# A change to a kernel

A Trainium2 kernel in raw Bass. Each change is traced through the code before it is run; then its result is given, and at the end why.

## The inputs

From the reference program:

~~~python
D_MODEL = 1024
BATCH = 1
SEQ = 256
DEPTH = 2
HEAD_DIM = 64
CONV_CH = 256
CONV_K = 31
SC_CH = 256
SC_K = 3
SWA_Q_HEADS = 4
SWA_KV_HEADS = 2
WINDOW = 128
BLOCK = 128
FOX_HEADS = 4
N_BUCKETS = 32
MAX_DISTANCE = 128
D_FF = 2816
N_BRANCH = 4
EPS = 1e-6
NEG_INF = -1e30
SWA_COLS = (SWA_Q_HEADS + 2 * SWA_KV_HEADS) * HEAD_DIM
FOX_COLS = 3 * FOX_HEADS * HEAD_DIM + FOX_HEADS
_SIZES = (CONV_CH, CONV_CH,
          SC_CH, SC_CH, SC_CH,
          SWA_Q_HEADS * HEAD_DIM, SWA_KV_HEADS * HEAD_DIM, SWA_KV_HEADS * HEAD_DIM,
          FOX_HEADS * HEAD_DIM, FOX_HEADS * HEAD_DIM, FOX_HEADS * HEAD_DIM, FOX_HEADS,
          N_BRANCH * D_MODEL)
SPLITS = tuple(int(s) for s in np.cumsum(_SIZES)[:-1])
IN_COLS = int(sum(_SIZES))
DEPTH_2 = 4
N_MIXERS = 3
MEM_LEN = 256
DA_HEADS = 8
DA_QK_DIM = 64
DA_V_DIM = 2 * DA_QK_DIM
Q_BLOCK = 128
REL_BUCKETS = 32
REL_MAX_DIST = 128
HG_EXPAND = 128
HG_HEADS = D_MODEL // HG_EXPAND
HG_V_DIM = D_MODEL // HG_HEADS
def setup_inputs(seed=0):
    out = dict(first_inputs(seed))
    for name, value in second_inputs(seed + 1).items():
        if name != "x":
            out[name + "_2"] = value
    return out
def setup_inputs(seed=0):
    import zlib
    import numpy as np
    out = dict(_drawn_inputs(seed))
    spreads = {}
    factors = {'conf_ln_b': 3.394,
     'swa_q_norm': 5.982,
     'swa_k_norm': 6.171,
     'swa_sink': 3.17,
     'fox_q_norm': 4.54,
     'fox_k_norm': 4.076,
     'norm_cross_2': 8.0,
     'norm_ffn_2': 3.164,
     'norm_mem_2': 8.0,
     'norm_final_2': 2.804,
     'da_lk1_2': 4.837,
     'da_lk2_2': 8.0,
     'da_subln_2': 4.53,
     'hg_lower_bounds_2': 6.729,
     'hg_onorm_2': 7.809,
     'sg_vnorm_2': 8.0}
    for name, (base, spread) in spreads.items():
        noise = np.random.default_rng([zlib.crc32(name.encode()), seed]).standard_normal(out[name].shape)
        drawn = base * np.exp(spread * noise) if base else spread * noise
        out[name] = __import__('jax').numpy.asarray(drawn.astype(out[name].dtype))
    for name, factor in factors.items():
        out[name] = (out[name] * factor).astype(out[name].dtype)
    return out
~~~

## The kernel

This version passes the check below. Parts that the changes do not touch are left out, as marked.

~~~python
import math
import numpy as np
import concourse.bass as bass
from concourse import mybir
F32 = mybir.dt.float32
F32R = mybir.dt.float32r
I32 = mybir.dt.int32
ALU = mybir.AluOpType
ACT = mybir.ActivationFunctionType
AX = mybir.AxisListType
P = 128
T = 256
TB = T // P
D = 1024
KD = D // P
DFF = 2816
FP = DFF // 256
UW = 2048
RING = 5
# ... lines 20 to 22 left out
CK, SK = 31, 3
NB = 32
PERIOD = 384
EPS = 1e-6
NEG = -1e30
# ... lines 28 to 34 left out
UNITS = L1 * (2 * 3 * FP + 34) + sum({"diff": 16, "hgrn": 20, "sgu": 12}[m] + 16 + 3 * FP for m in MIXERS)
# ... lines 36 to 53 left out
PCOL, NPAR = param_columns()
# ... lines 55 to 57 left out
def shape_constants():
# ... lines 59 to 82 left out
    for n, last in enumerate((128, 256)):
        row = np.where((dist >= 0) & (dist < last), bucket, NB)
        hot[row, n * PERIOD + np.arange(PERIOD)] = 1.0
    return c, hot
def build(nc, w_units, params_d, consts_d, hot_d, rel_d, x_d, mem_d, ws_d, bs_d, out_d,
          table_d, units=UNITS, stop_after=None):
# ... lines 89 to 95 left out
    raw = sb("raw", RING * UW)
    wl = sb("wl", RING * UW, F32R, offset=at[0] - 4 * RING * UW)
    wh = sb("wh", RING * UW, F32R)
    x = sb("x", KD * T)
    acts_at = at[0]
    ah = sb("ah", KD * T, F32R)
    al = sb("al", KD * T, F32R)
# ... lines 103 to 105 left out
    par = sb("par", NPAR)
# ... lines 107 to 117 left out
    def w(name, first, width, dt=F32):
# ... lines 119 to 124 left out
    sp = w("sp", 1088, 2 * (SK - 1 + T))
# ... lines 126 to 160 left out
    onehot = w("onehot", 10480, 2 * PERIOD)
    rel = w("rel", 11248, 16)
    trow = w("trow", 11264, 2 * PERIOD)
    def chunks(t, n=KD):
        return t[:, 0:n * T].rearrange("p (c t) -> p c t", c=n)
    def pcol(name, c=0, width=1, rows=P):
        first, size = PCOL[name]
        assert c + width <= size
        return par[0:rows, first + c:first + c + width]
    def ccol(name):
        first, size = CCOL[name]
        return con[:, first:first + size]
    ident = ccol("ident")
    G = [nc.alloc_psum_tensor(f"G{i}", [P, 512], F32) for i in range(4)]
    S = [nc.alloc_psum_tensor(f"S{i}", [P, 1024], F32) for i in range(2)]
    sem = {}
    def semaphore(name):
        sem[name] = nc.alloc_semaphore(name)
        return sem[name]
    raw_landed = [semaphore(f"raw_landed{i}") for i in range(RING)]
    high_ready = semaphore("high_ready")
# ... lines 182 to 187 stand in the diff
    memory_in = semaphore("memory_in")
    ones_ready = semaphore("ones_ready")
# ... lines 190 to 199 left out
    acts_ready = semaphore("acts_ready")
# ... lines 201 to 219 left out
    mixed_in = semaphore("mixed_in")
    vec_to_pe = semaphore("vec_to_pe")
    pe_to_vec = semaphore("pe_to_vec")
# ... lines 223 to 225 left out
    table_out = semaphore("table_out")
    bias_in = semaphore("bias_in")
    trow_ready = semaphore("trow_ready")
# ... lines 229 to 233 left out
    class Seen:
        def __init__(self):
            self.taken, self.given, self.last = {}, {}, None
        def next(self, s, k=1):
            self.taken[s.name] = self.taken.get(s.name, 0) + k
            return self.taken[s.name]
        def one(self, s):
            self.given[s.name] = self.given.get(s.name, 0) + 1
            self.last = s
            return 1
        def sofar(self, s):
            return self.given[s.name]
        def latest(self):
            return self.last, self.given[self.last.name]
# ... lines 248 to 262 left out
    def groups_cross():
        return [dict(nk=T, turn=range(4)) for g in range(2)]
# ... lines 265 to 278 stand in the diff
                    sp.wait_ge(unit_done, RING * i + (j + 1 - RING))
                    sp.dma_start(raw[:, j * UW:(j + 1) * UW], w_units[i * RING + j, :, :])\
                        .then_inc(raw_landed[j], 16)
            for c2 in range(KD // 2):
                sp.wait_ge(result, c2 + 1)
                sp.dma_start(out_d[:, 512 * c2:512 * (c2 + 1)], full[:, 512 * c2:512 * (c2 + 1)])\
                    .then_inc(stored, 16)
            sp.wait_ge(stored, 16 * (KD // 2))
        @block.gpsimd
        def _(pool):
            def low(n, j):
                pool.wait_ge(high_ready, n + 1)
# ... lines 291 to 297 stand in the diff
        def _(pe):
            c = Seen()
            unit = [0]
            gbank, sbank = [0], [0]
            expect = {}
            gfree, sfree = {}, {}
            def bank(ring, nxt, free, by, signals=1):
# ... lines 305 to 308 left out
                expect[by.name] = expect.get(by.name, 0) + signals
                free[k] = (by, expect[by.name])
                return ring[k % len(ring)]
            def g_bank(by):
                return bank(G, gbank, gfree, by)
            def s_bank(by, signals=1):
                return bank(S, sbank, sfree, by, signals)
            def g_bank_until(by, count):
                k = gbank[0]
                gbank[0] += 1
                if k - len(G) in gfree:
                    pe.wait_ge(*gfree[k - len(G)])
                gfree[k] = (by, count)
                return G[k % len(G)]
            def wcut(t, j, first, width):
                return t[:, j * UW + first:j * UW + first + width]
# ... lines 325 to 330 left out
            def features(out, j, xh, xl, fcs=2, col=256):
                for fc in range(fcs):
                    for k in range(KD):
                        parts = [(wcut(wh, j, k * 256 + fc * P, P), wcut(wl, j, k * 256 + fc * P, P),
# ... lines 335 to 344 stand in the diff
                        ins = product(out[:, fc * 256:fc * 256 + T], parts, k == 0 and fc == 0, k == KD - 1,
                                      skip_group_check=True)
                return ins
            def tokens_by_input(out, j, xh, xl, acts):
                for k in range(KD):
                    if k % 2 == 0:
                        pe.wait_ge(acts, c.next(acts))
                    for tb in range(TB):
                        a = k * T + tb * P
                        parts = [(xh[:, a:a + P], xl[:, a:a + P], wcut(wh, j, k * 256, 256), wcut(wl, j, k * 256, 256))]
# ... lines 355 to 357 left out
            def tokens(out, j, xh, xl, first=0, width=256, base=0):
                for tb in range(TB):
                    parts = [(xh[:, k * T + tb * P:k * T + tb * P + P], xl[:, k * T + tb * P:k * T + tb * P + P],
                              wcut(wh, j, k * 256 + first, width), wcut(wl, j, k * 256 + first, width))
# ... lines 362 to 364 left out
            def projection(count, by, xh, xl, acts=None, kind="features"):
                for u in range(count):
                    j = unit[0] % RING
                    out = g_bank(by)
                    pe.wait_ge(low_ready, unit[0] + 1)
                    first = acts if u == 0 else None
                    if kind == "features" and first is not None:
                        ins = features_by_input(out, j, xh, xl, first)
                    elif kind == "features":
                        ins = features(out, j, xh, xl)
                    elif first is not None:
                        ins = tokens_by_input(out, j, xh, xl, first)
                    else:
                        ins = tokens(out, j, xh, xl)
# ... lines 379 to 388 left out
            def keep_warm(n):
                k = gbank[0]
                if k - len(G) in gfree:
                    pe.wait_ge(*gfree[k - len(G)])
                for _ in range(n):
                    pe.matmul(G[k % len(G)][:, 0:P], ones[:, 0:P], ones[:, 0:P], start=True, stop=True)
# ... lines 395 to 411 left out
            def ffn(memory=False):
                n0 = unit[0]
                s0, v0 = expect.get("silu_ready", 0), c.taken.get("gated_ready", 0)
                g0 = gbank[0]
# ... lines 416 to 424 stand in the diff
                for u in range(2 * FP):
                    if u < 4:
                        free = gfree.get(g0 + u - 4)
                    else:
                        free = (silu_ready, s0 + u // 2 - 1) if u % 2 == 0 else (gated_ready, v0 + u // 2 - 1)
# ... lines 430 to 435 stand in the diff
                unit[0] += 2 * FP
                gbank[0] += 2 * FP
                expect["silu_ready"] = s0 + FP
                for k in range(4):
                    u = 2 * FP - 4 + k
# ... lines 441 to 446 stand in the diff
                    pe.wait_ge(gated_ready, u + (r0 + 1))
                    pe.wait_ge(low_ready, n + 1)
                    for kt in range(2):
                        for dc in range(KD):
                            out = y[dc // 4][:, (dc % 4) * T:(dc % 4 + 1) * T]
                            parts = [(wcut(wh, j, kt * D + dc * P, P), wcut(wl, j, kt * D + dc * P, P),
                                      gh[:, src + kt * T:src + kt * T + T],
                                      gl[:, src + kt * T:src + kt * T + T])]
                            ins = product(out, parts, first and kt == 0 and dc % 2 == 0,
                                          last and kt == 1, skip_group_check=True)
                    ins.then_inc(unit_done, 1)
                for u in range(FP - 2):
                    down((n1 + u) % RING, u, n1 + u, u * 512, u == 0, False)
                pe.wait_ge(gated_ready, r0 + FP)
                pe.wait_ge(low_ready, n1 + FP)
                for pair in range(KD // 2):
                    for u in (FP - 2, FP - 1):
                        j = (n1 + u) % RING
                        for dc in (2 * pair, 2 * pair + 1):
                            out = y[dc // 4][:, (dc % 4) * T:(dc % 4 + 1) * T]
                            parts = [(wcut(wh, j, kt * D + dc * P, P), wcut(wl, j, kt * D + dc * P, P),
# ... lines 468 to 503 left out
            def head_norm(src):
# ... lines 505 to 513 left out
                for half in range(2):
                    out = s_bank(copied)
                    for k in range(4):
                        hot = ident[0:KD, 4 * half + k:4 * half + k + 1].to_broadcast([KD, P])
                        ins = pe.matmul(out[:, k * T:(k + 1) * T], hot, root[0:KD, 0:T], start=True, stop=True)
                    ins.then_inc(pe_to_vec, 1)
# ... lines 520 to 528 left out
            def mix1(l):
                projection(1, copied, ah, al, acts_ready)
                projection(1, act_out, ah, al)
# ... lines 532 to 534 left out
                for k in range(KD):
                    ins = pe.matmul(out[0:4, 0:T], sp[:, 4 * k:4 * k + 4], x[:, k * T:(k + 1) * T],
                                    start=k == 0, stop=k == KD - 1)
                ins.then_inc(pe_to_vec, 1)
                projection(4, copied, ah, al)
                keys, both = g_bank(copied), g_bank(copied)
                pe.wait_ge(low_ready, unit[0] + 1)
                j = unit[0] % RING
                features(keys, j, ah, al, fcs=1)
                tokens(both, j, ah, al).then_inc(unit_done, 1)
# ... lines 545 to 547 left out
                def branch_part(k):
# ... lines 549 to 553 left out
                    pe.wait_ge(low_ready, unit[0] + 1)
                    j = unit[0] % RING
                    pe.wait_ge(acts_ready, c.next(acts_ready))
# ... lines 557 to 577 left out
                for first, last in ((0, 4), (4, 7)):
# ... lines 579 to 584 left out
                    ins.then_inc(pe_to_vec, 1)
# ... lines 586 to 629 left out
            def diff(i):
# ... lines 631 to 679 left out
                pe.matmul(out[:, 0:2], ones[0:HD, 0:P], small[0:HD, 16:18], start=True, stop=True)\
                    .then_inc(pe_to_vec, 1)
                projection(2, copied, ah, al)
                projection(2, copied, ah, al, kind="tokens")
                for p in range(4):
# ... lines 685 to 697 left out
                    if p < 2:
                        projection(1, copied, ah, al)
# ... lines 700 to 702 left out
                projection(4, x_ready, oh, ol, acts_ready)
            def hgrn(i):
                projection(2, copied, ah, al, acts_ready)
                row_sums()
                projection(2, copied, ah, al)
                projection(4, act_out, ah, al)
                projection(4, mem_copied, mh, ml)
                projection(4, copied, ah, al, kind="tokens")
                projection(4, act_out, ah, al)
# ... lines 712 to 717 left out
                ins.then_inc(pe_to_vec, 1)
                keep_warm(WARM["gating"])
                for _ in LEVELS:
                    pe.wait_ge(vec_to_pe, c.next(vec_to_pe))
                    for half in range(2):
# ... lines 723 to 727 left out
                        ins.then_inc(pe_to_vec, 1)
                    keep_warm(WARM["level"])
                pe.wait_ge(vec_to_pe, c.next(vec_to_pe))
                for half in range(2):
# ... lines 732 to 742 left out
                    ins.then_inc(pe_to_vec, 1)
                head_norm(he)
                projection(4, x_ready, hoh, hol, acts_ready)
            def sgu(i):
                projection(2, act_out, ah, al, acts_ready, kind="tokens")
                row_sums()
                projection(2, act_out, ah, al, kind="tokens")
                projection(4, act_out, ah, al)
                projection(2, mem_copied, mh, ml)
                pe.wait_ge(vec_to_pe, c.next(vec_to_pe))
                for n in range(2):
# ... lines 754 to 757 left out
                    ins.then_inc(pe_to_vec, 1)
                projection(2, mem_copied, mh, ml)
                projection(4, x_ready, soh, sol, acts_ready)
            def cross(i):
                projection(2, copied, ah, al, acts_ready)
                row_sums()
                projection(2, copied, ah, al)
# ... lines 765 to 786 left out
                cuts = c.taken[acts_ready.name]
                for half in range(2):
                    for g in range(2):
                        if half == 0:
                            pe.wait_ge(turned_in, c.next(turned_in, TB))
                        out = g_bank(mixed_in) if g == 0 else g_bank_until(acts_ready, cuts + 2 * half + 2)
                        for n in range(4):
                            f = 4 * half + n
                            ins = pv(out[:, n * P:(n + 1) * P],
                                     lambda b: vc[:, b * D + f * P:b * D + (f + 1) * P],
# ... lines 797 to 810 stand in the diff
                if kind != "ffn" and not consts[0]:
                    pe.wait_ge(consts_in, 16)
# ... lines 813 to 817 left out
        def _(act):
            c = Seen()
            unit = [0]
# ... lines 821 to 827 stand in the diff
            def s_next():
                sbank[0] += 1
                return S[(sbank[0] - 1) % len(S)]
            def high(n, j, turn):
                act.wait_ge(raw_landed[j], 16 * turn + 16)
                act.activation(wh[:, j * UW:(j + 1) * UW], raw[:, j * UW:(j + 1) * UW], ACT.Copy)\
                    .then_inc(high_ready, 1)
            def step(k=1):
                for _ in range(k):
# ... lines 837 to 839 left out
                    elif n < units:
                        high(n, n % RING, n // RING)
# ... lines 842 to 852 left out
            def first_high(n):
                act.wait_ge(raw_landed[n], 16)
                act.activation(wh[:, n * UW:(n + 1) * UW], raw[:, n * UW:(n + 1) * UW], ACT.Copy)\
                    .then_inc(high_ready, 1)
            def cut_input(gain):
                if inputs_read[0]:
                    act.wait_ge(unit_done, inputs_read[0])
                for k in range(KD // 2):
                    act.wait_ge(x_ready, c.next(x_ready))
                    for q in (2 * k, 2 * k + 1):
# ... lines 863 to 874 stand in the diff
                    act.activation(to, x[:, k * 512:(k + 1) * 512], ACT.Square)\
                        .then_inc(input_squared, c.one(input_squared))
                if not unit[0]:
                    for n in range(2, LEAD):
                        first_high(n)
                if unit[0] + LEAD < units:
                    high(unit[0] + LEAD, (unit[0] + LEAD) % RING, (unit[0] + LEAD) // RING)
# ... lines 882 to 901 left out
            def cut(dst=ah, pairs=range(KD // 2), src=full):
                for k in pairs:
                    act.wait_ge(full_ready, c.next(full_ready))
                    act.activation(dst[:, k * 512:(k + 1) * 512], src[:, k * 512:(k + 1) * 512],
                                          ACT.Copy).then_inc(acts_high, c.one(acts_high))
# ... lines 907 to 917 left out
            def passed(count):
                step(count)
                gbank[0] += count
            def copy_memory(n, u, values=False):
                act.wait_ge(unit_done, n + 1)
                bank = g_next()
                if values:
                    to = vc[:, :].rearrange("p (b n) -> p b n", b=2)[:, :, u * 256:(u + 1) * 256]
                    ins = act.activation(to, bank[:, :].rearrange("p (b n) -> p b n", b=2), ACT.Copy)
                else:
                    ins = act.activation(kc[:, u * 512:(u + 1) * 512], bank[:, :], ACT.Copy)
# ... lines 929 to 932 left out
            def out_units():
                owed[0] = KD // 2
                gbank[0] += KD // 2
            def ffn(gain, memory=False):
                cut_input(gain)
                if memory:
                    act.dma_start(memx[:, :], mem_d).then_inc(memory_in, 16)
# ... lines 940 to 947 stand in the diff
                    if u:
                        high(n + LEAD, (n0 + u + LEAD) % RING, turn_a)
                    act.wait_ge(scaled, p + (m0 + 1))
                    if wait:
                        act.wait_ge(gated, p + (v0 - 1))
                    s = (u // 2) % 2
# ... lines 954 to 959 stand in the diff
                    if memory and u == 8:
                        act.wait_ge(memory_in, 16)
# ... lines 962 to 971 left out
                gbank[0] += 2 * FP
                c.next(gated, FP)
                c.next(scaled, FP)
                sbank[0] += 2
# ... lines 976 to 978 left out
            def exps(groups, sink=None, scale=1.0):
                def exp(g):
# ... lines 981 to 990 left out
                        ins = act.activation(small[:, half + 12:half + 16], small[:, half + 12:half + 16],
                                             ACT.Exp)
# ... lines 993 to 999 stand in the diff
                    act.dma_start(to[:, h * T:(h + 1) * T], rows[:, 0:T]).then_inc(bias_in, 16)
            def mix1(l):
# ... lines 1002 to 1006 left out
                short = S[sbank[0] % len(S)][:, 512:1024]
# ... lines 1008 to 1017 left out
                act.activation(bh[:, 512:1024], short, ACT.Copy).then_inc(acts_high, c.one(acts_high))
# ... lines 1019 to 1022 left out
                gbank[0] += 1
# ... lines 1024 to 1030 left out
                def branch_part(k):
                    step()
                    if PARTS[k % 5] == "out":
                        sbank[0] += 2
# ... lines 1035 to 1039 left out
                def cut_gated(u):
                    act.wait_ge(full_ready, c.next(full_ready))
                    act.activation(bh[:, u * 512:(u + 1) * 512], gates[12 + u][:, :], ACT.Copy)\
# ... lines 1043 to 1045 left out
                sbank[0] += 1
# ... lines 1047 to 1051 left out
                sbank[0] += 2
                branch_part(4)
                shaped = S[sbank[0] % len(S)][:, 512:1024]
# ... lines 1055 to 1061 left out
                act.activation(bh[:, 0:512], shaped, ACT.Copy).then_inc(acts_high, c.one(acts_high))
# ... lines 1063 to 1069 left out
                for g, spec in enumerate(groups_mix1()):
# ... lines 1071 to 1073 left out
                    gbank[0] += spec["nk"] // P + 1
# ... lines 1075 to 1142 left out
            def cross(i):
# ... lines 1144 to 1153 left out
                gbank[0] += 2 * TB
                oh3 = chunks(oh)
                for half in range(2):
                    for g in range(2):
                        bank = g_next()
                        act.wait_ge(heads_out, c.next(heads_out))
                        act.activation(oh3[:, 4 * half:4 * half + 4, g * P:(g + 1) * P],
                                       bank[:, :].rearrange("p (c t) -> p c t", c=4), ACT.Copy)\
                            .then_inc(acts_high, c.one(acts_high))
                out_units()
            def hgrn(i):
# ... lines 1165 to 1190 left out
                sbank[0] += 1
# ... lines 1192 to 1197 left out
                sbank[0] += 2 * len(LEVELS) + 2
# ... lines 1199 to 1203 left out
                sbank[0] += 2
# ... lines 1205 to 1207 left out
            def sgu(i):
                cut_input(f"norm_mix{i}")
                act.dma_start(swt[:, :], ws_d).then_inc(bias_in, 16)
                act.dma_start(sbs[:, :], bs_d.to_broadcast([P, 1024])).then_inc(bias_in, 16)
# ... lines 1212 to 1233 left out
                sbank[0] += 2
                step(2)
                inputs_read[0] = unit[0]
                cut(soh)
# ... lines 1238 to 1261 stand in the diff
            def s_next():
                sbank[0] += 1
                return S[(sbank[0] - 1) % len(S)]
            def step(k=1):
                unit[0] += k
            def bc(ap, n):
                return ap.unsqueeze(2).to_broadcast([ap.shape[0], ap.shape[1], n])
            flag = small[:, 92:93]
            def low(k, src, dsth, dstl):
                dve.wait_ge(acts_high, c.next(acts_high))
                dve.tensor_tensor(dstl[:, k * 512:(k + 1) * 512], src[:, k * 512:(k + 1) * 512],
                                     dsth[:, k * 512:(k + 1) * 512].bitcast(F32), ALU.subtract)\
                    .then_inc(acts_ready, c.one(acts_ready))
# ... lines 1275 to 1293 left out
            def norm(src, gain, dsth=ah, dstl=al, dst=full):
                reciprocal_root(1.0 / D)
                for k in range(KD // 2):
# ... lines 1297 to 1301 left out
                        ins.then_inc(s, c.one(s))
                    dve.wait_ge(*c.latest())
# ... lines 1304 to 1309 stand in the diff
                    for q in (2 * k, 2 * k + 1):
                        ins = dve.scalar_tensor_tensor(al[:, q * T:(q + 1) * T], x[:, q * T:(q + 1) * T],
                                                       pcol(gain, q), ah[:, q * T:(q + 1) * T].bitcast(F32),
                                                       ALU.mult, ALU.subtract)
                    ins.then_inc(acts_ready, c.one(acts_ready))
                for k in range(KD // 2):
# ... lines 1316 to 1322 stand in the diff
                    dve.wait_ge(input_squared, c.next(input_squared))
                    last = k == KD // 2 - 1
                    s = added if last else vec_step
                    dve.tensor_tensor(full[:, 0:512] if last else total, total, full[:, k * 512:(k + 1) * 512],
# ... lines 1327 to 1344 left out
            along = rr[:, 0:T].unsqueeze(1).to_broadcast([P, 2, T])
            def per_token(n):
                return rr[:, T:T + TB].unsqueeze(2).to_broadcast([P, TB, n])
# ... lines 1348 to 1353 left out
            def lows(src=full, dsth=ah, dstl=al):
                for k in range(KD // 2):
                    low(k, src, dsth, dstl)
# ... lines 1357 to 1368 left out
            def passed(count):
                step(count)
                gbank[0] += count
            def residual_units():
                def one(u):
                    step()
                    dve.wait_ge(unit_done, unit[0])
                    xs = x[:, u * 512:(u + 1) * 512]
                    dve.tensor_tensor(xs, g_next()[:, :], xs, ALU.add).then_inc(x_ready, c.one(x_ready))
                update[0] = one
            def first_input(k):
                dve.wait_ge(x_in[k], 16)
# ... lines 1381 to 1402 left out
            def ffn(gain, factor, memory=False):
                r0, s0, v0 = (c.given.get("gated_ready", 0), c.taken.get("silu_ready", 0),
# ... lines 1405 to 1415 stand in the diff
                    s = (u // 2) % 2
                    sg = full[:, s * 512:(s + 1) * 512]
                    gate, value = G[(g0 + u - 1) % 4][:, :], G[(g0 + u) % 4][:, :]
# ... lines 1419 to 1427 left out
                    dve.tensor_copy(to_h, value).then_inc(gated_high, 1)
                    dve.wait_ge(gated_high, p + (h0 + 1))
# ... lines 1430 to 1435 stand in the diff
                        lows(memn, mh, ml)
                for s, k in ((gated_ready, r0), (gated, v0), (gated_high, h0), (scaled, m0), (up_scaled, w0)):
# ... lines 1438 to 1440 left out
                gbank[0] += 2 * FP
                y, done = [s_next(), s_next()], unit[0]
                def one(k):
                    if k < KD // 2 - 1:
                        dve.wait_ge(columns_done, c.next(columns_done))
                    else:
                        dve.wait_ge(unit_done, done)
                    xs = x[:, k * 512:(k + 1) * 512]
                    dve.scalar_tensor_tensor(xs, y[k // 2][:, (k % 2) * 512:(k % 2 + 1) * 512], factor, xs,
                                                ALU.mult, ALU.add).then_inc(x_ready, c.one(x_ready))
# ... lines 1451 to 1524 left out
            def mix1(l):
                cut_input(f"mix_norm{l}")
                dve.tensor_tensor(sp[:, 0:4 * KD].rearrange("p (k h) -> p k h", h=4),
# ... lines 1528 to 1543 left out
                dve.wait_ge(pe_to_vec, c.next(pe_to_vec))
# ... lines 1545 to 1587 left out
                def low_of(src, u):
                    dve.wait_ge(acts_high, c.next(acts_high))
                    dve.tensor_tensor(bl[:, u * 512:(u + 1) * 512], src,
                                      bh[:, u * 512:(u + 1) * 512].bitcast(F32), ALU.subtract)\
                        .then_inc(acts_ready, c.one(acts_ready))
# ... lines 1593 to 1645 left out
                def low_gated(u):
                    low_of(gates[12 + u], u)
                    dve.wait_ge(acts_ready, c.sofar(acts_ready))
# ... lines 1649 to 1651 left out
                dve.wait_ge(pe_to_vec, c.next(pe_to_vec))
# ... lines 1653 to 1655 left out
                for k in range(2):
                    a = acc[:, k * T:(k + 1) * T]
                    s = copied if k else vec_step
                    dve.tensor_tensor(a, a, mean, ALU.subtract).then_inc(s, c.one(s))
# ... lines 1660 to 1667 left out
                for first, last in ((0, 4), (4, 7)):
                    dve.wait_ge(pe_to_vec, c.next(pe_to_vec))
# ... lines 1670 to 1713 left out
                def between(g):
                    for k in range(*BETWEEN[g]):
                        if k == 6:
                            low_of(shaped, 0)
                            dve.wait_ge(acts_ready, c.sofar(acts_ready))
# ... lines 1719 to 1757 left out
            def diff(i):
# ... lines 1759 to 1794 left out
                dve.wait_ge(pe_to_vec, c.next(pe_to_vec))
# ... lines 1796 to 1799 left out
                dve.scalar_tensor_tensor(small[:, 80:81], lam[:, 1:2], -init, small[:, 18:19],
                                         ALU.add, ALU.subtract).then_inc(copied, c.one(copied))
# ... lines 1802 to 1835 left out
                def cut_heads(p):
                    bank = g_next()
                    dve.wait_ge(acts_high, c.next(acts_high))
                    dve.scalar_tensor_tensor(ol[:, p * 512:(p + 1) * 512], bank[:, :], small[:, 81:82],
                                             oh[:, p * 512:(p + 1) * 512].bitcast(F32), ALU.mult, ALU.subtract)\
                        .then_inc(acts_ready, c.one(acts_ready))
# ... lines 1842 to 1887 left out
            def head_norm(chunk, dsth, dstl):
                head_roots(KD, P)
                for half in range(2):
                    dve.wait_ge(pe_to_vec, c.next(pe_to_vec))
# ... lines 1892 to 1898 left out
            def cross(i):
# ... lines 1900 to 1914 left out
                for half in range(2):
                    for g in range(2):
                        b3 = g_next()[:, :].rearrange("p (c t) -> p c t", c=4)
                        dve.wait_ge(acts_high, c.next(acts_high))
                        pieces = ((0, 4, mixed_in),) if g == 0 else ((0, 2, acts_ready), (2, 4, acts_ready))
# ... lines 1920 to 1926 left out
            def hgrn(i):
# ... lines 1928 to 1950 left out
                dve.tensor_tensor(lb, lb, e4[:, :, 0], ALU.subtract).then_inc(vec_step, c.one(vec_step))
# ... lines 1952 to 2032 left out
                dve.wait_ge(pe_to_vec, c.next(pe_to_vec))
# ... lines 2034 to 2037 left out
                for k, lv in enumerate(LEVELS):
# ... lines 2039 to 2046 left out
                    for half in range(2):
                        dve.wait_ge(pe_to_vec, c.next(pe_to_vec))
                        mask = masks[:, k * P:(k + 1) * P].unsqueeze(1).to_broadcast([P, 8, P])
# ... lines 2050 to 2054 left out
                for half in range(2):
                    dve.wait_ge(pe_to_vec, c.next(pe_to_vec))
# ... lines 2057 to 2068 left out
            def sgu(i):
# ... lines 2070 to 2075 left out
                dve.tensor_tensor(w3, w3, ccol("tril").unsqueeze(1).to_broadcast([P, 8, P]), ALU.mult)\
# ... lines 2077 to 2089 left out
                for n in range(2):
                    dve.wait_ge(pe_to_vec, c.next(pe_to_vec))
# ... lines 2092 to 2121 left out
            dve.wait_ge(ones_ready, c.sofar(ones_ready))
            dve.wait_ge(par_in, 16)
            consts = [False]
# ... lines 2125 to 2131 stand in the diff
                 "cross": lambda: cross(l)}[kind]()
            for k in range(KD // 2):
# ... lines 2134 to 2140 left out
def column_unit(a):
    return a.reshape(KD, P, 256).transpose(1, 0, 2).reshape(P, UW)
def row_unit(a):
    return a.reshape(2, P, D).transpose(1, 0, 2).reshape(P, UW)
# ... lines 2145 to 2183 left out
def parameters(v):
    out = np.zeros((P, NPAR), np.float32)
    def put(name, a):
        first, width = PCOL[name]
# ... lines 2188 to 2217 left out
def layout(v):
    consts, hot = shape_constants()
    rel = np.full((NB + 1, 12), NEG, np.float32)
    rel[0:NB, 0:4] = v["rel_bias"]
    rel[0:NB, 4:12] = v["rel_bias_2"].T
    ws = v["sg_w_s_2"][0].transpose(2, 0, 1).reshape(P, 8 * P)
    arrays = {"w_units": weight_units(v), "params": parameters(v), "consts": consts, "hot": hot,
              "rel": rel, "x_in": feature_major(v["x"][0]), "mem_in": feature_major(v["mem_2"][0]),
# ... lines 2226 to 2241 left out
~~~

## The check

Each version is built for the chip and then run in the instruction-level simulator with its race detector on. The run must end, and the outputs must be finite and agree with the reference within bounds. A version can fail by a data race, a semaphore race, a deadlock, NaN or inf, wrong values, a read of memory that it has not written, or a refusal by the build. The simulator fills memory that was never written with NaN and refuses most reads of bytes that still belong to an earlier tile.

## Change 1, to the kernel above

~~~diff
--- before.py
+++ after.py
@@ -182,6 +182,9 @@
     low_ready = semaphore("low_ready")
     unit_done = semaphore("unit_done")
     x_in = [semaphore(f"x_in{k}") for k in range(KD // 2)]
+    first_landed = semaphore("first_landed")
+    first_high_ready = semaphore("first_high_ready")
+    first_low_ready = semaphore("first_low_ready")
     par_in = semaphore("par_in")
     tables_in = semaphore("tables_in")
     consts_in = semaphore("consts_in")
@@ -265,14 +268,18 @@
     with nc.Block() as block:
         @block.sync
         def _(sp):
-            sp.dma_start(par[:, :], params_d).then_inc(par_in, 16)
+            sp.dma_start(par[:, 0:KD], params_d[:, 0:KD]).then_inc(par_in, 16)
             for k in range(KD // 2):
-                sp.dma_start(x[:, k * 512:(k + 1) * 512], x_d[:, k * 512:(k + 1) * 512]).then_inc(x_in[k], 16)
-            sp.dma_start(raw[:, 0:UW], w_units[0, :, :]).then_inc(raw_landed[0], 16)
-            sp.dma_start(onehot[0:NB + 1, :], hot_d).then_inc(tables_in, 16)
-            sp.dma_start(rel[0:NB + 1, 0:12], rel_d).then_inc(tables_in, 16)
+                cols = slice(k * 512, (k + 1) * 512)
+                sp.dma_start(x[:, cols], x_d[:, cols]).then_inc(x_in[k], 16)
+                sp.dma_start(raw[:, cols], w_units[0, :, cols])\
+                    .then_inc(raw_landed[0] if k == KD // 2 - 1 else first_landed, 16)
             for n in range(1, RING):
                 sp.dma_start(raw[:, n * UW:(n + 1) * UW], w_units[n, :, :]).then_inc(raw_landed[n], 16)
+                if n == 1:
+                    sp.dma_start(onehot[0:NB + 1, :], hot_d).then_inc(tables_in, 16)
+                    sp.dma_start(rel[0:NB + 1, 0:12], rel_d).then_inc(tables_in, 16)
+            sp.dma_start(par[:, KD:NPAR], params_d[:, KD:NPAR]).then_inc(par_in, 16)
             sp.dma_start(con[:, :], consts_d).then_inc(consts_in, 16)
             with sp.Fori(1, units // RING) as i:
                 for j in range(RING):
@@ -291,7 +298,10 @@
                 pool.tensor_tensor(wl[:, j * UW:(j + 1) * UW], raw[:, j * UW:(j + 1) * UW],
                                    wh[:, j * UW:(j + 1) * UW].bitcast(F32), ALU.subtract)\
                     .then_inc(low_ready, 1)
-            with pool.Fori(0, units // RING) as i:
+            pool.wait_ge(low_ready, 2)
+            for j in range(2, RING):
+                low(j, j)
+            with pool.Fori(1, units // RING) as i:
                 for j in range(RING):
                     low(RING * i + j, j)
         @block.tensor
@@ -335,10 +345,12 @@
                                   xh[:, k * T:(k + 1) * T], xl[:, k * T:(k + 1) * T])]
                         ins = product(out[:, fc * col:fc * col + T], parts, k == 0, k == KD - 1)
                 return ins
-            def features_by_input(out, j, xh, xl, acts):
+            def features_by_input(out, j, xh, xl, acts, pieces=False):
                 for k in range(KD):
                     if k % 2 == 0:
                         pe.wait_ge(acts, c.next(acts))
+                    if k % 2 == 0 and pieces:
+                        pe.wait_ge(*((low_ready, 1) if k == KD - 2 else (first_low_ready, k // 2 + 1)))
                     for fc in range(2):
                         parts = [(wcut(wh, j, k * 256 + fc * P, P), wcut(wl, j, k * 256 + fc * P, P),
                                   xh[:, k * T:(k + 1) * T], xl[:, k * T:(k + 1) * T])]
@@ -416,9 +428,10 @@
                 def unit_of(j, u, n, free):
                     if free is not None:
                         pe.wait_ge(*free)
-                    pe.wait_ge(low_ready, n + 1)
+                    if n:
+                        pe.wait_ge(low_ready, n + 1)
                     if u == 0:
-                        ins = features_by_input(G[g0 % 4], n0 % RING, ah, al, acts_ready)
+                        ins = features_by_input(G[g0 % 4], n0 % RING, ah, al, acts_ready, pieces=n == 0)
                     else:
                         ins = features(G[(g0 + j) % 4], (n0 + j) % RING, ah, al)
                     ins.then_inc(unit_done, 1)
@@ -430,6 +443,8 @@
                     unit_of(u, u, n0 + u, free)
                     if u == 1:
                         row_sums()
+                    if n0 == 0 and u == 2:
+                        bias_tables()
                     if memory and u == 13:
                         norm_sums(memn)
                         c.next(acts_ready, KD // 2)
@@ -441,6 +456,8 @@
                     gfree[gbank[0] - 4 + k] = ((silu_ready, s0 + u // 2 + 1) if u % 2 == 0
                                                else (gated_ready, v0 + u // 2 + 1))
                 n1 = unit[0]
+                if not n0:
+                    pe.wait_ge(trow_ready, 2)
                 y = [s_bank(x_ready, 2), s_bank(x_ready, 2)]
                 r0 = c.taken.get("gated_ready", 0)
                 def down(j, u, n, src, first, last):
@@ -797,14 +814,13 @@
                                      pt2[:, g * 1024:(g + 1) * 1024], f // 2, T)
                         ins.then_inc(heads_out, 1)
                 projection(4, x_ready, oh, ol, acts_ready)
-            pe.wait_ge(tables_in, 2 * 16)
-            for n in range(2):
-                ins = pe.matmul(G[n][0:12, 0:PERIOD], rel[0:NB + 1, 0:12],
-                                onehot[0:NB + 1, n * PERIOD:(n + 1) * PERIOD], start=True, stop=True)
-            ins.then_inc(pe_to_vec, 1)
-            gbank[0] = 2
+            def bias_tables():
+                pe.wait_ge(tables_in, 2 * 16)
+                for n in range(2):
+                    ins = pe.matmul(S[1][0:12, n * 512:n * 512 + PERIOD], rel[0:NB + 1, 0:12],
+                                    onehot[0:NB + 1, n * PERIOD:(n + 1) * PERIOD], start=True, stop=True)
+                ins.then_inc(pe_to_vec, 1)
             expect[x_ready.name] = KD // 2
-            gfree[0] = gfree[1] = (trow_ready, 2)
             pe.wait_ge(ones_ready, 3)
             consts = [False]
             for kind, blk, l, which in stages:
@@ -821,7 +837,7 @@
             early = [0]
             inputs_read = [0]
             owed = [0]
-            gbank, sbank = [2], [0]
+            gbank, sbank = [0], [0]
             def g_next():
                 gbank[0] += 1
                 return G[(gbank[0] - 1) % len(G)]
@@ -863,12 +879,17 @@
                         ins = act.activation(ah[:, q * T:(q + 1) * T], x[:, q * T:(q + 1) * T], ACT.Copy,
                                              scale=pcol(gain, q))
                     ins.then_inc(acts_high, c.one(acts_high))
+                    if not unit[0]:
+                        cols = slice(k * 512, (k + 1) * 512)
+                        last = k == KD // 2 - 1
+                        act.wait_ge(*((raw_landed[0], 16) if last else (first_landed, 16 * (k + 1))))
+                        act.activation(wh[:, cols], raw[:, cols], ACT.Copy)\
+                            .then_inc(high_ready if last else first_high_ready, 1)
                     if owed[0] and owed[0] >= KD // 2 - k:
                         owed[0] -= 1
                         step()
                 first_sum = S[sbank[0] % len(S)]
                 if not unit[0]:
-                    first_high(0)
                     first_high(1)
                 for k in range(KD // 2):
                     to = full[:, k * 512:(k + 1) * 512] if k else first_sum[:, 512:1024]
@@ -940,8 +961,6 @@
                 n0, v0, m0 = unit[0], c.taken.get("gated", 0), c.taken.get("scaled", 0)
                 input_root()
                 warm(ACT.Silu)
-                if not n0:
-                    send_tables()
                 early[0] = 0
                 g0 = gbank[0]
                 def pair(u, p, n, turn_a, turn_b, wait):
@@ -954,6 +973,8 @@
                     act.activation(full[:, s * 512:(s + 1) * 512], G[(g0 + u) % 4][:, :], ACT.Silu)\
                         .then_inc(silu_ready, 1)
                     high(n + LEAD + 1, (n0 + u + LEAD + 1) % RING, turn_b)
+                    if not n0:
+                        send_tables(p)
                 for u in range(0, 2 * FP, 2):
                     n = n0 + u
                     pair(u, u // 2, n, (n + LEAD) // RING, (n + LEAD + 1) // RING, u >= 4)
@@ -993,7 +1014,7 @@
                     ins.then_inc(exp_ready, c.one(exp_ready))
                 return exp
             def load_bias(to, heads, first):
-                act.wait_ge(table_out, 2 * 16)
+                act.wait_ge(table_out, 12 * 16)
                 for h in range(heads):
                     rows = table_d[first + h, :, :].rearrange("a b -> (a b)")
                     rows = rows[P - 1:P - 1 + P * (PERIOD - 1)].rearrange("(q n) -> q n", q=P)
@@ -1238,24 +1259,27 @@
                 copy_memory(unit[0] - 2, 2)
                 copy_memory(unit[0] - 1, 3)
                 out_units()
-            def send_tables():
-                act.wait_ge(trow_ready, 2)
-                for n, heads, first in ((0, 4, 0), (1, 8, 4)):
-                    act.dma_start(table_d[first:first + heads, :, :],
-                                  trow[first:first + heads, n * PERIOD:(n + 1) * PERIOD]
-                                  .unsqueeze(1).to_broadcast([heads, P, PERIOD])).then_inc(table_out, 16)
+            def send_tables(p):
+                if p == 1:
+                    act.wait_ge(trow_ready, 2)
+                heads = {10: (10, 11)}.get(p, (p - 1,)) if p else ()
+                for head in heads:
+                    n = 0 if head < 4 else 1
+                    act.dma_start(table_d[head:head + 1, :, :],
+                                  trow[head:head + 1, n * PERIOD:(n + 1) * PERIOD]
+                                  .unsqueeze(1).to_broadcast([1, P, PERIOD])).then_inc(table_out, 16)
             act.wait_ge(ones_ready, 3)
             act.wait_ge(par_in, 16)
             for kind, blk, l, which in stages:
                 {"ffn": lambda: ffn(ffn_params(blk, l, which)[0], before_memory(blk, l, which)), "mix1": lambda: mix1(l), "diff": lambda: diff(l),
                  "hgrn": lambda: hgrn(l), "sgu": lambda: sgu(l), "cross": lambda: cross(l)}[kind]()
             norm(x, None)
-            act.wait_ge(table_out, 2 * 16)
+            act.wait_ge(table_out, 12 * 16)
         @block.vector
         def _(dve):
             c = Seen()
             unit = [0]
-            gbank, sbank = [2], [0]
+            gbank, sbank = [0], [0]
             def g_next():
                 gbank[0] += 1
                 return G[(gbank[0] - 1) % len(G)]
@@ -1304,6 +1328,12 @@
                     if k:
                         low(k - 1, dst, dsth, dstl)
                 low(KD // 2 - 1, dst, dsth, dstl)
+            def first_low(k):
+                cols = slice(k * 512, (k + 1) * 512)
+                last = k == KD // 2 - 1
+                dve.wait_ge(*((high_ready, 1) if last else (first_high_ready, k + 1)))
+                dve.tensor_tensor(wl[:, cols], raw[:, cols], wh[:, cols].bitcast(F32), ALU.subtract)\
+                    .then_inc(low_ready if last else first_low_ready, 1)
             def cut_input(gain):
                 def low_part(k):
                     dve.wait_ge(acts_high, c.next(acts_high))
@@ -1316,7 +1346,14 @@
                     update[0](k)
                     if k:
                         low_part(k - 1)
+                        if not unit[0]:
+                            first_low(k - 1)
                 low_part(KD // 2 - 1)
+                if not unit[0]:
+                    first_low(KD // 2 - 1)
+                    dve.wait_ge(high_ready, 2)
+                    dve.tensor_tensor(wl[:, UW:2 * UW], raw[:, UW:2 * UW], wh[:, UW:2 * UW].bitcast(F32),
+                                      ALU.subtract).then_inc(low_ready, 1)
                 total = S[sbank[0] % len(S)][:, 512:1024]
                 dve.wait_ge(input_squared, c.next(input_squared))
                 for k in range(1, KD // 2):
@@ -1405,11 +1442,6 @@
                               c.given.get("gated", 0))
                 h0, m0, w0 = (c.given.get(s, 0) for s in ("gated_high", "scaled", "up_scaled"))
                 cut_input(gain)
-                if not unit[0]:
-                    dve.wait_ge(pe_to_vec, c.next(pe_to_vec))
-                    for n in range(2):
-                        dve.tensor_copy(trow[0:12, n * PERIOD:(n + 1) * PERIOD], G[n][0:12, 0:PERIOD])\
-                            .then_inc(trow_ready, c.one(trow_ready))
                 input_root()
                 n0, g0 = unit[0], gbank[0]
                 def pair(u, p, n, at_p):
@@ -1430,6 +1462,11 @@
                     dve.tensor_tensor(to_l, value, to_h.bitcast(F32), ALU.subtract).then_inc(gated_ready, 1)
                 for p in range(FP):
                     pair(2 * p + 1, p, n0 + 2 * p + 1, 512 * p)
+                    if not n0 and p == 0:
+                        dve.wait_ge(pe_to_vec, c.next(pe_to_vec))
+                        for n in range(2):
+                            dve.tensor_copy(trow[0:12, n * PERIOD:(n + 1) * PERIOD], S[1][0:12, n * 512:n * 512 + PERIOD])\
+                                .then_inc(trow_ready, c.one(trow_ready))
                     if memory and p == 7:
                         scale_memory()
                     if memory and p == 9:
@@ -2125,7 +2162,8 @@
             for kind, blk, l, which in stages:
                 if kind != "ffn" and not consts[0]:
                     dve.wait_ge(consts_in, 16)
-                    dve.wait_ge(table_out, 2 * 16)
+                    dve.wait_ge(table_out, 12 * 16)
+                    dve.wait_ge(par_in, 2 * 16)
                     consts[0] = True
                 {"ffn": lambda: ffn(*ffn_params(blk, l, which), before_memory(blk, l, which)), "mix1": lambda: mix1(l),
                  "diff": lambda: diff(l), "hgrn": lambda: hgrn(l), "sgu": lambda: sgu(l),
~~~

### Trace

1. Hunks in order.
- Semaphores `first_landed`, `first_high_ready`, `first_low_ready` added.
- Sync queue: `par` split at column KD, unit 0 of `raw` split into four 512-column pieces, the `onehot` and `rel` loads moved after unit 1.
- Pool: starts at unit 2 after `low_ready` 2.
- PE: `features_by_input` takes `pieces`; `unit_of` skips its wait for n = 0; `bias_tables()` runs after u == 2 and writes S[1]; a `trow_ready` wait precedes `y`; the old table matmuls in G[0] and G[1] are removed.
- ACT: gbank starts at 0; `cut_input` makes the high pieces of unit 0; `send_tables(p)` runs once per pair; the `table_out` waits become 12 * 16.
- DVE: gbank starts at 0; `first_low` added, with the low part of unit 1; the table copy moves after pair 0 and reads S[1]; waits `table_out` 12 * 16 and `par_in` 32.

2. Unit 0 pieces. KD = 8, so k runs 0..3 with columns 0:512, 512:1024, 1024:1536, 1536:2048. The weight column for input chunk q is q * 256, so piece k holds chunks 2k and 2k+1. PE at chunk 0 waits `first_low_ready` 1, at 2 waits 2, at 4 waits 3, at 6 waits `low_ready` 1. DVE gives `first_low_ready` for k = 0, 1, 2 and `low_ready` for k = 3. The counts agree.

3. Does `raw_landed[0]` keep its turn count? Only the last piece increments it, by 16. Turn 1 waits 32, as before, and `first_high(0)` is gone. Closed by `.then_inc(raw_landed[0] if k == KD // 2 - 1 else first_landed, 16)`.

4. Does `first_landed` name its piece? Three DMAs increment one semaphore with no wait between them, while ACT waits 16, 32, 48. The Trainium skill (DMA: Bandwidth & Descriptors) says that DMAs in flight sharing a semaphore can satisfy an intermediate count before the earlier one has landed, and that completion is not FIFO per issuing engine. The waits of 48 and of `raw_landed[0]` 16 are sound; 16 and 32 can be met by increments of later pieces. This is a possible fault, depending on the order in which engines finish. `par_in` has the same shape: ACT waits 16 while two DMAs increment it, the second issued much later.

5. Who increments `low_ready`? DVE gives 1 and 2, and Pool gives the rest after `pool.wait_ge(low_ready, 2)`. Pool then does units 2, 3, 4 and enters the loop at i = 1, unit 5. No unit is skipped or doubled. Every increment from Pool is ordered behind both from DVE.

6. Can the start stall? DVE `first_low(0)` waits `first_high_ready` 1. ACT gives it after `x_ready` 1, which DVE gave in `update[0](0)`. At k = 3 DVE has issued all of `update`, so ACT reaches the last piece and `first_high(1)`, which gives `high_ready` 2. DVE then makes unit 1's low. No cycle there.

7. Is S[1] free for the tables? The first `first_sum` is S[0], because sbank is 0. `bias_tables` writes S[1][0:12, 0:384] and S[1][0:12, 512:896], one bank each, 1536 bytes of 2048. The operands are SBUF and the output PSUM, all legal for PE. DVE reads each region from PSUM and writes SBUF, which is legal too. `pe.wait_ge(trow_ready, 2)` stands before `y` is taken, so the FFN output cannot overwrite unread tables. How `row_sums` picks its bank stands in omitted lines; the printed `first_sum` is in the other tensor.

8. Does the table copy stall? DVE finishes pair 0 (units 0 and 1) and waits `pe_to_vec`. PE gives it after unit 2, which needs `low_ready` 3 from Pool and no freed bank, since u < 4 and `gfree.get` returns None. It closes. With gbank at 0 on PE, ACT and DVE, all three agree on G[0] for unit 0.

9. Parameters. The gain columns of the first FFN must lie in 0:KD; `param_columns` is omitted, so this cannot be tested. ACT itself never waits `par_in` 32, but its `cut_input` in the first non-FFN stage waits `x_ready`, which DVE gives after its own `par_in` wait of 32. That part closes.

10. The table sends. FP = 2816 // 256 = 11. ACT runs `for u in range(0, 2 * FP, 2)` with p = u // 2, so p is 0..10. The line is `heads = {10: (10, 11)}.get(p, (p - 1,)) if p else ()`.
- p = 0: none.
- p = 1: waits `trow_ready` 2, sends head 0.
- p = 2: head 1. p = 5: head 4, where n becomes 1.
- p = 9: head 8.
- p = 10: the dictionary entry applies, heads 10 and 11.
Is head 9 sent anywhere? It would need p - 1 = 9, so p = 10, and there the dictionary replaces that default. There is no p = 11. The sent set is 0..8, 10, 11.

11. The count. Nine single sends and two at the end make 11 DMAs, so `table_out` reaches 11 * 16 = 176. Could another stage add the missing 16? `if not n0` holds only for the FFN whose first unit is 0, and the printed increments of `table_out` are only in `send_tables`. The wait on DVE before its first non-FFN stage is `dve.wait_ge(table_out, 12 * 16)`, that is 192. The count never gets there. The removed form had two DMAs and waits of 32, which balanced; the new form needs twelve and issues eleven.

12. What follows. DVE stops before `mix1`, so it gives no further `x_ready`. ACT in its next `cut_input` waits on `act.wait_ge(x_ready, ...)` and stops. PE stops on `acts_ready`. `unit_done` then stops rising, and the sync queue stops at its ring wait. No engine can supply the sixteenth-step increment, so this holds on every schedule. Had the wait passed, row 9 of `table_d` would be read by `load_bias` without having been written.

13. Weighing. The shared `first_landed` (and `par_in`) is met earlier in time, but is a fault that depends on completion order and on how the detector treats one queue. The missing head 9 is certain: 176 against 192. The remaining new accesses (S[1] tables, the split unit 0, Pool's new start) close by `trow_ready`, `first_low_ready` and `low_ready` 2. The forecast is a hang at the `table_out` wait of DVE, with a semaphore race on `first_landed` as the main alternative.

Verdict before the run: it deadlocks (chance of passing: 3 in 100).

### Result

The version failed with a semaphore race.

~~~text
SemaphoreRace: Activation (I-24920) waits for semaphore $112 first_landed >= 16, which can be met by SP (I-116) (incremented it to 16) and also by SP (I-120) (incremented it to 48): on hardware the wait may pass after either.
~~~

## Trying a fix

Step 4 found this: Activation's wait for $112 `first_landed` >= 16 counts I-116, but SP's I-120 also feeds it. Each piece needs its own semaphore; `par_in`, named there too, needs the same split. Steps 10 and 11 name head 9, which must also be sent.

~~~diff
--- before.py
+++ after.py
@@ -183,5 +183,6 @@
     unit_done = semaphore("unit_done")
     x_in = [semaphore(f"x_in{k}") for k in range(KD // 2)]
-    first_landed = semaphore("first_landed")
+    first_landed = [semaphore(f"first_landed{k}") for k in range(KD // 2 - 1)]
+    par_rest_in = semaphore("par_rest_in")
     first_high_ready = semaphore("first_high_ready")
     first_low_ready = semaphore("first_low_ready")
@@ -274,5 +275,5 @@
                 sp.dma_start(x[:, cols], x_d[:, cols]).then_inc(x_in[k], 16)
                 sp.dma_start(raw[:, cols], w_units[0, :, cols])\
-                    .then_inc(raw_landed[0] if k == KD // 2 - 1 else first_landed, 16)
+                    .then_inc(raw_landed[0] if k == KD // 2 - 1 else first_landed[k], 16)
             for n in range(1, RING):
                 sp.dma_start(raw[:, n * UW:(n + 1) * UW], w_units[n, :, :]).then_inc(raw_landed[n], 16)
@@ -280,5 +281,5 @@
                     sp.dma_start(onehot[0:NB + 1, :], hot_d).then_inc(tables_in, 16)
                     sp.dma_start(rel[0:NB + 1, 0:12], rel_d).then_inc(tables_in, 16)
-            sp.dma_start(par[:, KD:NPAR], params_d[:, KD:NPAR]).then_inc(par_in, 16)
+            sp.dma_start(par[:, KD:NPAR], params_d[:, KD:NPAR]).then_inc(par_rest_in, 16)
             sp.dma_start(con[:, :], consts_d).then_inc(consts_in, 16)
             with sp.Fori(1, units // RING) as i:
@@ -883,5 +884,5 @@
                         cols = slice(k * 512, (k + 1) * 512)
                         last = k == KD // 2 - 1
-                        act.wait_ge(*((raw_landed[0], 16) if last else (first_landed, 16 * (k + 1))))
+                        act.wait_ge(*((raw_landed[0], 16) if last else (first_landed[k], 16)))
                         act.activation(wh[:, cols], raw[:, cols], ACT.Copy)\
                             .then_inc(high_ready if last else first_high_ready, 1)
@@ -1263,5 +1264,5 @@
                 if p == 1:
                     act.wait_ge(trow_ready, 2)
-                heads = {10: (10, 11)}.get(p, (p - 1,)) if p else ()
+                heads = {10: (9, 10, 11)}.get(p, (p - 1,)) if p else ()
                 for head in heads:
                     n = 0 if head < 4 else 1
@@ -2164,5 +2165,5 @@
                     dve.wait_ge(consts_in, 16)
                     dve.wait_ge(table_out, 12 * 16)
-                    dve.wait_ge(par_in, 2 * 16)
+                    dve.wait_ge(par_rest_in, 16)
                     consts[0] = True
                 {"ffn": lambda: ffn(*ffn_params(blk, l, which), before_memory(blk, l, which)), "mix1": lambda: mix1(l),
~~~

Each piece and each half of `par` now has one DMA on its own semaphore, so a wait of 16 names its transfer. Heads 0 to 8 plus 9, 10 and 11 make twelve sends, matching 192. Three more semaphores are allocated, likely within the 256 on the core, of which some are reserved. The remaining risk lies in left-out lines: whether the first gain lies in columns 0 to KD, and which bank `row_sums` uses. These weigh less than the closed counts. Chance of passing: 80 in 100.

The patched version passed the check.

The run confirms that the three changes together pass the check; it was not run on a chip. The `first_landed[k]` split cures the reported race and keeps the piecewise start, at the price of two more semaphores; `par_rest_in` is the third that the try counts. The last piece still shares `raw_landed[0]` with the loads of later turns, which are issued only after a wait for `unit_done`. The `par_rest_in` split and the added head 9 follow from the code, but no run tested either alone. The forecast's doubts about the gain columns and the bank of `row_sums` concern left-out lines.

## Why change 1 failed

For a wait for at least a count, an increment that it did not count, and that can stand in for some of what it counted, must be ordered after the wait or after the increments that it counted. The pieces are loaded from the sync queue with no wait between them, so the increments of the later ones are ordered after neither, and the Trainium skill's page "DMA: Bandwidth & Descriptors" lets loads in flight fill each other's count.

Before the change one load of unit 0 fed `raw_landed[0]` and one load fed `par_in`, so 16 could mean only that load.

A chip could be harmed. Each load adds +1 per engine share as it lands, so 16 can be reached before all of piece 0 has landed. ACT would then copy into `wh` bytes of `raw` that the load has not yet written. No chip run shows it.

The trace in hindsight. Step 4 reached the cause but called it "a possible fault, depending on the order in which engines finish", and step 13 put it below the hang. It was assumed, unchecked, that the race needs an unlucky finish. The checker asks only whether different increments can meet the wait. ACT meets this wait in its first `cut_input`, long before DVE's `table_out` wait, so the printed code fixed the ranking.

Steps 10 and 11 hold by the code, and a hang would likely follow (not run). The patched version lacks that fault, because its entry for p = 10 is `(9, 10, 11)`. Step 12's "sixteenth-step increment" should read the twelfth DMA's 16.

Step 4's remark on `par_in` also stands: ACT's wait for 16 could be met by either DMA, likely a second race (not run). The patched version moves the later load to `par_rest_in`.

To carry over. When several increments feed one semaphore, as those of a split load do, check each wait below the total: every increment that it does not count, and that can stand in for some of what it counts, must be ordered after the wait or after the increments that it counts. If one is ordered after neither, forecast a semaphore race, ahead of any hang met later.
